# A change to a kernel

A Trainium2 kernel in raw Bass. Each change is traced through the code before it is run; then its result is given, and at the end why.

## The inputs

From the reference program:

~~~python
D_MODEL = 1024
BATCH = 1
SEQ = 128
DEPTH = 2
DEC_BATCH = 1
DEC_SEQ = 256
PAST_LEN = 128
GRID_W = 64
D_CONV = D_MODEL // 4
D_HYENA = D_MODEL // 4
D_ATTN = D_MODEL - D_CONV - D_HYENA
DIFF_DK = 64
N_HEADS = D_ATTN // (2 * DIFF_DK)
DIFF_DV = 2 * DIFF_DK
IN_COLS = 2 * D_CONV + 3 * D_HYENA + 3 * D_ATTN
CONV_WIDTH = 31
SHORT_WIDTH = 3
HYENA_ORDER = 2
HYENA_EMB = 17
HYENA_BANDS = (HYENA_EMB - 1) // 2
HYENA_HIDDEN = 64
HYENA_MIN_DECAY = math.log(1e-2) / 1.5
HYENA_MAX_DECAY = math.log(1e-2) / 0.3
N_EXPERTS = 64
TOP_K = 8
N_GROUPS = 8
TOPK_GROUPS = 4
GROUP_SCORE_TOP = 2
D_EXPERT = 256
D_SHARED = 256
ROUTED_SCALE = 2.5
EXPERT_BLOCK = 128
Q_BLOCK = 128
ROPE_BASE = 10000.0
EPS = 1e-6
N_MOD = 6
kernel_name = 'diff_hymba_flow_step'
~~~

The reference program's inputs, by name, type and shape:

~~~text
x_prompt: float32 [1, 128, 1024]
x_sample: float32 [1, 256, 1024]
cache_k: float32 [1, 2, 4, 128, 128]
cache_v: float32 [1, 2, 4, 128, 128]
c: float32 [1, 1024]
c_ctx: float32 [1024]
w_mod: float32 [2, 1024, 6144]
b_mod: float32 [2, 6144]
g_pre_mix: float32 [2, 1024]
g_post_mix: float32 [2, 1024]
g_pre_ffn: float32 [2, 1024]
g_post_ffn: float32 [2, 1024]
w_in: float32 [2, 1024, 2816]
w_out: float32 [2, 1024, 1024]
conv_w: float32 [2, 31, 256]
conv_b: float32 [2, 256]
conv_ln_g: float32 [2, 256]
conv_ln_b: float32 [2, 256]
hy_short_w: float32 [2, 3, 768]
hy_short_b: float32 [2, 768]
hy_w1: float32 [2, 17, 64]
hy_b1: float32 [2, 64]
hy_w2: float32 [2, 64, 64]
hy_b2: float32 [2, 64]
hy_freq: float32 [2, 64]
hy_w3: float32 [2, 64, 1024]
hy_bias: float32 [2, 2, 256]
lam_q1: float32 [2, 64]
lam_k1: float32 [2, 64]
lam_q2: float32 [2, 64]
lam_k2: float32 [2, 64]
subln_g: float32 [2, 128]
router_w: float32 [2, 1024, 64]
router_b: float32 [2, 64]
exp_w_gate: float32 [2, 64, 1024, 256]
exp_w_up: float32 [2, 64, 1024, 256]
exp_w_down: float32 [2, 64, 256, 1024]
sh_w_gate: float32 [2, 1024, 256]
sh_w_up: float32 [2, 1024, 256]
sh_w_down: float32 [2, 256, 1024]
~~~

## The kernel

This version passes the check below. Parts that the changes do not touch are left out, as marked.

~~~python
import math
from contextlib import ExitStack
import concourse.bass as bass
from concourse import mybir
F32 = mybir.dt.float32
F32R = mybir.dt.float32r
ALU = mybir.AluOpType
ACT = mybir.ActivationFunctionType
AX = mybir.AxisListType.X
P = 128
DM = 1024
KD = DM // P
DEPTH = 2
NT = 3
TOK = NT * P
# ... lines 16 to 23 left out
NE = 64
DE = 256
# ... lines 26 to 31 left out
NPC = 6
BIG = 1.0e30
REPL = -3.0e38
# ... lines 35 to 63 left out
    def do(self, ins, sem):
        self.sig(ins, sem)
        self.wait(sem)
def build(nc, I, O):
    lam_init = [0.8 - 0.6 * math.exp(-0.3 * l) for l in range(DEPTH)]
    with ExitStack() as ctx:
        def sb(name, shape, dt=F32, c=ctx):
            return c.enter_context(nc.sbuf_tensor(name, shape, dt))
        X = sb("X", [P, NT, DM])
        with ExitStack() as ht:
            HT = sb("HT", [P, KD, TOK], c=ht)
        YH = sb("YH", [P, DM], F32R)
        YL = sb("YL", [P, DM], F32R)
        SCAT = sb("SCAT", [P, 2, TOK], F32R)
        sb("unused", [P, KD * TOK - 2 * DM - 2 * TOK])
        RING = sb("RING", [P, SLOTS * CHW])
        GROW = sb("GROW", [P, 2, DM])
# ... lines 81 to 88 left out
        SCR = sb("SCR", [P, 1088])
        RSM = sb("RSM", [P, 200])
        NRD = sb("NRD", [P, 1], mybir.dt.int32)
        IDX = sb("IDX", [P, 2], mybir.dt.int32)
        h_rows = nc.dram_tensor("h_rows", [TOK, DM], F32, kind="Internal").ap()
        PASSED = sb("PASSED", [1, 32])
        with ExitStack() as mx:
# ... lines 96 to 102 left out
            KS = sb("KS", [P, NT, 2, 2, 256], c=mx)
            QT = sb("QT", [P, NH, TOK], c=mx)
            KT = sb("KT", [P, NH, 512], c=mx)
            VC = sb("VC", [P, NH, P], c=mx)
# ... lines 107 to 113 stand in the diff
            WDH = sb("WDH", [P, 2, 2, 512], F32R, c=me)
            WDL = sb("WDL", [P, 2, 2, 512], F32R, c=me)
            EH = sb("EH", [P, 2, KD, P], F32R, c=me)
            EL = sb("EL", [P, 2, KD, P], F32R, c=me)
            AH = sb("AH", [P, 2, P], F32R, c=me)
            AL = sb("AL", [P, 2, P], F32R, c=me)
            SEL_ = sb("SELT", [P, NT, P], F32R, c=me)
            RHE = sb("RHE", [P, NT, 4], F32R, c=me)
            RH = sb("RH", [P, NT, NE, 2], F32R, c=me)
        RS3 = SCR[:, 0:192].rearrange("p (t e) -> p t e", t=NT)
        SEL = SCR[:, 192:384].rearrange("p (t e) -> p t e", t=NT)
        MAX8 = SCR[:, 384:576].rearrange("p (t g e) -> p t g e", t=NT, g=8)
        WTOK = SCR[:, 576:768].rearrange("p (t e) -> p t e", t=NT)
        SELM = SCR[:, 768:960].rearrange("p (t e) -> p t e", t=NT)
        MSK = SCR[:, 960:1024]
        REP = SCR[:, 1024:1088]
        GSC = RSM[:, 0:24].rearrange("p (t g) -> p t g", t=NT)
        CM1 = RSM[:, 24:88].rearrange("p (i j) -> p i j", i=8)
        CM2 = RSM[:, 88:152].rearrange("p (i j) -> p i j", i=8)
        RNK, PEN, TOP = RSM[:, 152:160], RSM[:, 160:168], RSM[:, 168:176]
        SUM = RSM[:, 176:178]
# ... lines 135 to 142 stand in the diff
            return CST[0:rows, a:b]
        def par(name, rows=P):
            a, b = PAR[name]
            return PR[0:rows, a:b]
        ident = cst("ident")
# ... lines 148 to 171 left out
        def piece(q, b):
            if q < 4:
                ks = slice(2 * q, 2 * q + 2)
# ... lines 175 to 185 left out
        class Mix:
            def __init__(self, l):
# ... lines 188 to 191 left out
                self.pe_piece = sem(f"pe_piece_{l}")
# ... lines 193 to 221 left out
                self.a_y = sem(f"a_y_{l}")
                self.y_ready = sem(f"y_ready_{l}")
                self.sc_done = sem(f"sc_done_{l}")
        mixes = [Mix(l) for l in range(DEPTH)]
        (pe_hid, pe_filt, pe_spec, mod_used, mod_half, pe_mod, pe_grow, pe_hT, pe_u, pe_ztr, pe_zspec, pe_conv, pe_ln, pe_qk,
         pe_S, pe_PT, pe_O, pe_OT, pe_y, pe_rt, pe_tk, pe_pos) = map(sem, (
# ... lines 228 to 234 left out
        (d_cond, d_fr, d_arg, d_filt, d_mod, d_ms, d_xn, d_hT, d_u, d_cv, d_sc, d_rope, d_ln, d_zs, d_gate,
         d_max, d_P, d_oms, d_on, d_yms, d_x, d_rt, d_tk, d_pos, d_res, d_lam) = map(sem, (
# ... lines 237 to 240 left out
        K_FILT, K_MOD, K_AU, K_DU, K_CV, K_SC, K_ROPE, K_LN, K_ZS, K_GATE, K_P, K_RT, K_POS = (
# ... lines 242 to 254 left out
        def _(sp):
# ... lines 256 to 281 left out
            def routed(m, l, e, b, before):
                sp.wait_ge(m.w_split, (NPC - 1) * before)
                sp.wait_ge(m.w_split4, before)
# ... lines 285 to 288 left out
            for l in range(DEPTH):
# ... lines 290 to 308 left out
                for t in range(NT):
                    sp.wait_ge(a_tk, 3 * l + t + 1)
                    sp.wait_ge(d_tk, 3 * l + t + 1)
                    sp.dma_start(h_rows[t * P:(t + 1) * P], HTOK[:, t, :]).then_inc(m.h_out, 16)
                routed(m, l, 1, 0, 1)
                sp.wait_ge(d_pos, K_POS * (l + 1))
# ... lines 315 to 320 left out
                with sp.If(rounds > 1):
                    with sp.Fori(1, rounds) as r:
                        with sp.Fori(0, NE // 2) as i:
                            routed(m, l, 2 * i, 1, r * NE + 2 * i)
                            routed(m, l, 2 * i + 1, 0, r * NE + (2 * i + 1))
                sp.wait_ge(m.w_split, rounds * (NE * (NPC - 1)) + (NPC - 1))
                sp.wait_ge(m.w_split4, rounds * NE + 1)
# ... lines 328 to 336 left out
        def _(pool):
# ... lines 338 to 342 left out
            def mixture_pool(l):
# ... lines 344 to 349 left out
                def split(E, b):
                    after(m.w_round, NPC * E + (NPC + 5))
                    src, high, low = piece(4, b)
                    nc.gpsimd.tensor_tensor(low, src, high.bitcast(F32), ALU.subtract).then_inc(m.w_split4, 1)
                def select(E, e, free=True):
# ... lines 355 to 360 left out
                    for t in range(NT):
                        nc.gpsimd.tensor_scalar(SEL_[:, t, :], cst("iota")[:, 0:P], PCOL[:, t:t + 1], None,
                                                ALU.is_equal).then_inc(m.p_sel, 1)
# ... lines 364 to 369 left out
                def step(E, e, b, prev=True, nxt=True, nxt2=True):
                    if nxt2:
                        select(E + 2, e + 2)
                    if prev:
                        after(m.sc_done, E - 1)
                    after(m.d_list, E + 1)
                    nc.gpsimd.tensor_scalar(SCAT[:, b, :], cst("iota"), LST[:, b, 3:4], None, ALU.is_equal).then_inc(m.p_scat, 1)
                    if nxt2:
                        gather(E + 2, b)
                    if nxt:
                        split(E + 1, b)
                def a_round(E0, first):
                    if first:
                        split(E0 - 1, 0)
                    select(E0, 0, free=not first)
                    if first:
                        pool.wait_ge(m.h_out, 16 * NT)
                    gather(E0, 0, free=not first)
                    select(E0 + 1, 1)
                    gather(E0 + 1, 1, free=not first)
                    split(E0, 1)
                    step(E0, 0, 0, prev=False)
                    step(E0 + 1, 1, 1, prev=False)
                    with pool.Fori(1, NE // 2 - 1) as i:
                        step(2 * i + E0, 2 * i, 0)
                        step(2 * i + (E0 + 1), 2 * i + 1, 1)
                    step(E0 + (NE - 2), NE - 2, 0, nxt2=False)
                    step(E0 + (NE - 1), NE - 1, 1, nxt=False, nxt2=False)
                    after(m.sc_done, E0 + NE)
                pool.wait_ge(d_pos, K_POS * (l + 1))
                rounds = pool.value_load(NRD[0:1, 0:1], min_val=1, max_val=NT)
                a_round(0, True)
                with pool.If(rounds > 1):
                    with pool.Fori(1, rounds) as r:
                        nc.gpsimd.tensor_scalar(POS, POS, -float(P), None, ALU.add).then_inc(m.p_shift, 1)
                        after(m.p_shift, r)
                        a_round(NE * r, False)
# ... lines 407 to 419 left out
        def _(pe):
# ... lines 421 to 427 left out
            def mod_chunk(l, i):
# ... lines 429 to 433 left out
                sec, part = divmod(i, 2)
                for hf in range(2):
                    if part == 0 and sec > 0:
                        pe.wait_ge(a_mod, 12 * l + 2 * sec - 1 + hf)
                    for c in range(4):
                        mm = nc.tensor.matmul(PS[hf][0:2, :], COND[:, 4 * part + c, :], w[:, c, hf * 512:(hf + 1) * 512],
                                              start=(part == 0 and c == 0), stop=(part == 1 and c == 3))
                    if hf == 0:
                        if part == 1:
                            mm.then_inc(mod_half, 1)
                mm.then_inc(mod_used, 1)
                if part == 0 and sec > 0:
                    mod_columns(l, sec - 1)
            def spectra(l, q):
# ... lines 448 to 451 left out
                for part, f in ((0, FA), (1, FB)):
                    if q == 0:
                        w = cst("cf1" if part == 0 else "sf1")
                        mm = nc.tensor.matmul(PS[b + part][:, :], w, f[:, 0, :], start=True, stop=True)
                    else:
                        w = cst("cf2" if part == 0 else "sf2").rearrange("p (t f) -> p t f", t=2)
                        for t in range(2):
                            mm = nc.tensor.matmul(PS[b + part][:, :], w[:, t, (q - 1) * P:q * P], f[:, 1 + t, :],
                                                  start=(t == 0), stop=(t == 1))
                mm.then_inc(pe_spec, 1)
            def gate_rows(l, r):
                for cond in range(2):
                    if cond == 1:
                        pe.wait_ge(a_grow, 4 * (2 * l + r) + 2)
                    for k in range(KD):
                        mm = nc.tensor.matmul(PS[6 + k // 4][:, (k % 4) * P:(k % 4 + 1) * P],
                                              GC[:, r, k, cond:cond + 1].to_broadcast([P, P]), ident,
# ... lines 469 to 502 left out
            def split_down(m, E, hf):
                if hf == 0:
                    pe.wait_ge(m.w_split4, E + 2)
                else:
                    pe.wait_ge(m.w_split, (NPC - 1) * E + 2 * (NPC - 1))
            def mixture_pe(l):
                m = mixes[l]
                for t in range(NT):
                    pe.wait_ge(m.sh_el, t + 1)
                    if t == 0:
                        pe.wait_ge(a_rt, l + 1)
                    for q in range(4):
# ... lines 515 to 530 stand in the diff
                    mm.then_inc(m.sh_at, 1)
                    pe.wait_ge(m.sh_al, t + 1)
                    if t == 0:
                        pe.wait_ge(a_tk, 3 * (l + 1))
                        pe.wait_ge(d_tk, 3 * (l + 1))
                    for hf in range(2):
# ... lines 537 to 542 stand in the diff
                        pe.wait_ge(m.rows_in[b], n)
                    else:
                        pe.wait_ge(m.a_eh, 2 * E + 1)
                        pe.wait_ge(m.d_el, 2 * E + 1)
                    for c in range(4):
                        k = 4 * h + c
                        mm = nc.tensor.transpose(PS[7][:, c * P:(c + 1) * P], XG[:, b, k * P:(k + 1) * P], ident)
                    mm.then_inc(m.pe_rows, 1)
                def lists(E):
                    pe.wait_ge(m.p_sel, NT * E + NT)
# ... lines 553 to 569 stand in the diff
                        pe.wait_ge(m.w_split, (NPC - 1) * E + (NPC + q))
                        if q == 0 or (q == 2 and not nxt):
                            pe.wait_ge(m.a_eh, 2 * E + (q // 2 + 1))
                            pe.wait_ge(m.d_el, 2 * E + (q // 2 + 1))
# ... lines 574 to 588 stand in the diff
                    else:
                        pe.wait_ge(m.y_ready, 2 * E)
                    if nxt2:
                        lists(E + 2)
                    pe.wait_ge(m.d_act, E + 1)
                    for j in range(2):
# ... lines 595 to 601 stand in the diff
                            pe.wait_ge(m.d_al, E + 1)
# ... lines 603 to 608 stand in the diff
                    lists(E0 + 1)
                    pe.wait_ge(m.d_list, E0 + 2)
                    rows(E0, 0, 0, 16 * half + 16)
                    rows(E0, 1, 0, None)
                    step(E0, 0, 16 * half + 16, prev=False)
                    step(E0 + 1, 1, 16 * half + 32)
                    with pe.Fori(1, NE // 2 - 1) as i:
                        step(2 * i + E0, 0, 16 * i + (16 * half + 16))
# ... lines 617 to 623 stand in the diff
                        a_round(NE * r, NE // 2 * r)
            for l in range(DEPTH):
                pe.wait_ge(const_in, 32)
                pe.wait_ge(par_in, 16 * (l + 1))
# ... lines 628 to 635 left out
                for t in range(NT):
# ... lines 637 to 639 left out
                    for half in range(2):
                        mm = nc.tensor.matmul(PS[b + half][:, :], HID[:, 4, t * P:(t + 1) * P],
                                              par("w3", 64)[:, half * 512:(half + 1) * 512], start=True, stop=True)
# ... lines 643 to 656 left out
                for n in range(10):
# ... lines 658 to 661 left out
                    w = RING[:, (i % SLOTS) * CHW + (n % 4) * DM:(i % SLOTS) * CHW + (n % 4 + 1) * DM].rearrange(
# ... lines 663 to 679 left out
                for c in range(2):
                    mm = nc.tensor.matmul(PS[6][:, 0:TOK], cst("mean"), CN[:, c, :], start=(c == 0), stop=(c == 1))
# ... lines 682 to 694 left out
                    mm = nc.tensor.matmul(PS[6][:, 0:TOK], cst("mean"), SG[:, c, :], start=(c == 0), stop=(c == 1))
# ... lines 696 to 804 left out
        def _(act):
            own = Own(act)
            sc = nc.scalar
            def grow(l, r):
                g = GROW[:, :, :].rearrange("t c (q k) -> t c k q", k=KD)
                for cond in range(2):
                    act.wait_ge(pe_grow, 2 * (2 * l + r) + cond + 1)
                    for b in range(2):
                        own.sig(sc.activation(g[:, cond, 4 * b:4 * b + 4, :],
                                              PS[6 + b][:, :].rearrange("t (k q) -> t k q", k=4), ACT.Copy), a_grow)
            def squares(l, r):
                if l + r > 0:
                    act.wait_ge(d_x, 6 * l + 3 * r)
                for t in range(NT):
                    own.wait(a_ss)
                    own.sig(sc.activation(SCR[:, 0:DM], X[:, t, :], ACT.Square, accum_out=ST[:, t:t + 1]), a_ss)
            def features(l, r):
                for k in range(KD):
                    act.wait_ge(pe_hT, 8 * (2 * l + r) + k + 1)
                    own.sig(sc.activation(HT[:, k, 0:P], PS[4 + k % 2][:, 0:P], ACT.Identity,
                                          bias=MODC[:, 3 * r, k, 0:1], scale=ASC[:, r, k, 0:1]), a_hT)
            def y_squares(l, r, ready):
                for t in range(NT):
                    for hf in range(2):
                        ready(t, hf)
                        own.sig(sc.activation(SCR[:, 0:512], PS[2 * t + hf][:, :], ACT.Square,
                                              accum_out=ST[:, 6 + 2 * t + hf:7 + 2 * t + hf]), a_yss)
                        own.wait(a_yss)
            def mixture_act(l):
# ... lines 834 to 836 left out
                def rnd(q, b):
                    src, high, _ = piece(q, b)
                    sc.activation(high, src, ACT.Copy).then_inc(m.w_round, 1)
                def tokens(t):
                    if t == 2:
                        act.wait_ge(m.sh_gu, 1)
                    sc.activation(EH[:, t % 2, :, :], HT[:, :, t * P:(t + 1) * P], ACT.Copy).then_inc(m.sh_eh, 1)
# ... lines 844 to 848 left out
                for n in range(6):
                    if n % 2 == 0:
                        act.wait_ge(pe_tk, 6 * l + n + 1)
                        own.sig(sc.activation(HTOK[:, n // 2, 0:512], PS[n][:, :], ACT.Copy), a_tk)
                    if n < 4:
                        rnd(2 + n, 0)
# ... lines 855 to 863 stand in the diff
                        tokens(2)
                    act.wait_ge(m.sh_at, t + 1)
                    if t > 0:
                        act.wait_ge(m.sh_dn, t)
                    sc.activation(AH[:, :, :].rearrange("p j s -> p (j s)"), PS[7][:, 0:DE], ACT.Copy).then_inc(m.sh_ah, 1)
                rounds = act.value_load(NRD[0:1, 0:1], min_val=1, max_val=NT)
                def rows(E, h, b):
                    act.wait_ge(m.pe_rows, 2 * E + (h + 1))
                    sc.activation(EH[:, b, 4 * h:4 * h + 4, :].rearrange("p k s -> p (k s)"), PS[7][:, :],
                                  ACT.Copy).then_inc(m.a_eh, 1)
                def step(E, b, raw_n, prev=True, nxt=True):
# ... lines 875 to 895 stand in the diff
                    raws(1, 48 * half + 48)
                    for q in range(NPC):
                        rnd(q, 1)
# ... lines 899 to 905 stand in the diff
                    step(E0 + (NE - 2), 0, 48 * half + (48 * (NE // 2 - 1) + 96))
                    step(E0 + (NE - 1), 1, None, nxt=False)
                    act.wait_ge(m.sc_done, E0 + NE)
                act.wait_ge(m.sh_dn, NT)
                a_round(0, 0)
                with act.If(rounds > 1):
                    with act.Fori(1, rounds) as r:
                        a_round(NE * r, NE // 2 * r)
            act.wait_ge(const_in, 32)
            own.sig(sc.activation(COND[:, :, :].rearrange("p k c -> p (k c)"), cst("cond"), ACT.Sigmoid), a_cond)
            for l in range(DEPTH):
                act.wait_ge(par_in, 16 * (l + 1))
                squares(l, 0)
                for n in range(2):
                    act.wait_ge(d_arg, 8 * l + 4 * (n + 1))
                    own.sig(sc.activation(HID[:, 3 + n, :], HID[:, 2, :], ACT.Sin, scale=2 * math.pi), a_hid)
                act.wait_ge(d_fr, 5 * (l + 1))
                own.sig(sc.activation(ST[:, 34:36], ST[:, 32:34], ACT.Exp), a_lam)
                def mod_rows(sec):
                    for hf in range(2):
# ... lines 926 to 929 left out
                        sc.activation(MROW[:, sec % 2, hf * 512:(hf + 1) * 512], PS[hf][0:2, :], ACT.Copy).then_inc(a_mod, 1)
                mod_rows(0)
                mod_rows(1)
                for q in range(NT):
                    act.wait_ge(pe_spec, NT * l + q + 1)
                    for part in range(2):
                        own.sig(sc.activation(KS[:, q, part, :, :].rearrange("p o n -> p (o n)"),
                                              PS[2 + 2 * (q % 2) + part][:, :], ACT.Copy), a_spec)
# ... lines 938 to 945 left out
                for n in range(19):
# ... lines 947 to 949 left out
                    if n < 4:
                        own.sig(sc.activation(SG[:, n // 2, :], PS[n % 6][:, 0:TOK], ACT.Sigmoid), a_u)
                    elif n < 10:
                        own.sig(sc.activation(RW[:, n - 4, 1:1 + P], PS[n % 6][:, 0:P], ACT.Copy), a_u)
                        own.sig(sc.activation(RW[:, n - 4, 2 + P:2 + P + 256], PS[n % 6][:, P:TOK], ACT.Copy), a_u)
                    else:
                        c, t = divmod(n - 10, 3)
                        if n == 10:
                            act.wait_ge(pe_spec, NT * (l + 1))
                        own.sig(sc.activation(QKV[:, t, 512 * c:512 * (c + 1)], PS[n % 6][:, :], ACT.Copy), a_u)
                for h in range(NH):
                    act.wait_ge(pe_qk, 8 * l + 2 * h + 1)
                    own.sig(sc.activation(QT[:, h, :], PS[(2 * h) % 4][:, 0:TOK], ACT.Copy), a_qk)
# ... lines 963 to 978 left out
                for i in range(NUN + 2):
# ... lines 980 to 989 left out
                    if 1 <= i <= NUN:
# ... lines 991 to 993 left out
                        own.sig(sc.activation(PT[:, u % 2, 0:kn * P], PS[4][:, 0:kn * P], ACT.Copy), a_PT)
                        act.wait_ge(pe_O, NUN * l + u + 1)
                        own.wait(a_oss)
                        own.sig(sc.activation(SCR[:, 0:P], PS[5][:, 0:P], ACT.Square,
                                              accum_out=ST[:, 56 + u % 2:57 + u % 2]), a_oss)
                    if i >= 2:
# ... lines 1000 to 1002 left out
                        own.sig(sc.activation(YT[:, 4 + h, t * P:(t + 1) * P], PS[6][:, 0:P], ACT.Identity,
                                              scale=ST[:, 38:39]), a_OT)
                own.wait(a_oss)
                def y_ready(t, hf):
                    act.wait_ge(pe_y, 6 * l + 3 * hf + t + 1)
                y_squares(l, 0, y_ready)
# ... lines 1009 to 1012 left out
                own.sig(sc.activation(RS3, PS[6][:, 0:NT * NE].rearrange("p (t e) -> p t e", t=NT), ACT.Sigmoid), a_rt)
# ... lines 1014 to 1019 left out
        def _(dve):
# ... lines 1021 to 1023 left out
            def normalise(l, r):
                dve.wait_ge(a_ss, 3 * (2 * l + r + 1))
                do(v.tensor_scalar(ST[:, 3:6], ST[:, 0:3], 1.0 / DM, EPS, ALU.mult, ALU.add), d_ms)
# ... lines 1027 to 1029 left out
            def features(l, r):
                for k in range(KD):
                    dve.wait_ge(pe_hT, 8 * (2 * l + r) + k + 1)
                    sig(v.tensor_scalar(HT[:, k, P:TOK], PS[k % 4][:, P:TOK], ASC[:, r, k, 1:2], MODC[:, 3 * r, k, 1:2],
                                        ALU.mult, ALU.add), d_hT)
            def residual(l, r):
                dve.wait_ge(a_yss, 12 * l + 6 * (r + 1))
                s = ST[:, 6:12].rearrange("p (t h) -> p t h", h=2)
                do(v.tensor_tensor(ST[:, 18:21], s[:, :, 0], s[:, :, 1], ALU.add), d_yms)
                do(v.tensor_scalar(ST[:, 12:15], ST[:, 18:21], 1.0 / DM, EPS, ALU.mult, ALU.add), d_yms)
                dve.wait_ge(p_pow, K_POW * l + POW[f"y{r}"])
                dve.wait_ge(a_grow, 4 * (2 * l + r + 1))
                for t in range(NT):
                    c = 0 if t == 0 else 1
                    for hf in range(2):
                        cols = slice(hf * 512, (hf + 1) * 512)
                        do(v.scalar_tensor_tensor(out=SCR[:, cols], in0=PS[2 * t + hf][:, :], scalar=ST[:, 15 + t:16 + t],
# ... lines 1047 to 1080 stand in the diff
                    do(v.tensor_copy(RH[:, c, :, 0], w), d_pos)
                    do(v.tensor_tensor(RH[:, c, :, 1], w, RH[:, c, :, 0].bitcast(F32), ALU.subtract), d_pos)
                    do(v.tensor_copy(RHE[:, c, 2:3], cst("tokid")[:, c:c + 1]), d_pos)
                    do(v.tensor_scalar(RHE[:, c, 3:4], cst("tokid")[:, c:c + 1], 0.0, None, ALU.mult), d_pos)
                dve.wait_ge(pe_pos, l + 1)
                before = PS[7][:, 0:NT * NE].rearrange("p (t e) -> p t e", t=NT)
                do(v.scalar_tensor_tensor(out=POS, in0=before, scalar=256.0, in1=SELM, op0=ALU.mult, op1=ALU.mult), d_pos)
                do(v.tensor_tensor(POS, POS, SELM, ALU.add), d_pos)
                do(v.tensor_scalar(POS, POS, -1.0, None, ALU.add), d_pos)
                do(v.tensor_reduce(RSM[:, 190:191], PS[7][:, NT * NE:(NT + 1) * NE], AX, ALU.max), d_pos)
                do(v.tensor_scalar(RSM[:, 191:192], RSM[:, 190:191], P / 256.0, 1.0, ALU.is_gt, ALU.add), d_pos)
                do(v.tensor_scalar(RSM[:, 192:193], RSM[:, 190:191], 2 * P / 256.0, RSM[:, 191:192], ALU.is_gt, ALU.add), d_pos)
                do(v.tensor_copy(NRD[:, :], RSM[:, 192:193]), d_pos)
            def mixture_dve(l):
                m = mixes[l]
                def split(n, q, b):
                    dve.wait_ge(m.w_round, n)
                    src, high, low = piece(q, b)
                    v.tensor_tensor(low, src, high.bitcast(F32), ALU.subtract).then_inc(m.w_split, 1)
                def tokens(t):
                    dve.wait_ge(m.sh_eh, t + 1)
                    v.tensor_tensor(EL[:, t % 2, :, :], HT[:, :, t * P:(t + 1) * P], EH[:, t % 2, :, :].bitcast(F32),
                                    ALU.subtract).then_inc(m.sh_el, 1)
                dve.wait_ge(kv_out, 32 * (l + 1))
                tokens(0)
                split(1, 0, 0)
                split(2, 1, 0)
                for t in range(NT):
                    dve.wait_ge(pe_tk, 6 * l + 2 * t + 2)
                    sig(v.tensor_copy(HTOK[:, t, 512:1024], PS[2 * t + 1][:, :]), d_tk)
# ... lines 1111 to 1119 stand in the diff
                    v.tensor_tensor(ACTV, PS[6][:, DE:2 * DE], ACTV, ALU.mult).then_inc(m.sh_act, 1)
                    if t == 0:
                        tokens(2)
# ... lines 1123 to 1128 stand in the diff
                    high, low = [x[:, b, 4 * h:4 * h + 4, :].rearrange("p k s -> p (k s)") for x in (EH, EL)]
                    v.tensor_tensor(low, PS[7][:, :], high.bitcast(F32), ALU.subtract).then_inc(m.d_el, 1)
                def lst(E, b, old=True):
                    dve.wait_ge(m.pe_list, E + 1)
# ... lines 1133 to 1135 left out
                    dve.wait_ge(m.d_lcp, E + 1)
                    v.tensor_tensor(LST[:, b, 0:1], LST[:, b, 1:2], LST[:, b, 2:3], ALU.add).then_inc(m.d_lw, 1)
                    v.tensor_copy(IDX[:, b:b + 1], LST[:, b, 3:4]).then_inc(m.d_list, 1)
                def step(E, b, nxt=True, nxt2=True):
# ... lines 1140 to 1148 stand in the diff
                    dve.wait_ge(m.d_lw, E + 1)
                    dve.wait_ge(m.a_sig, E + 1)
                    v.scalar_tensor_tensor(out=ACTV, in0=PS[6][:, 0:DE], scalar=LST[:, b, 0:1], in1=SGM,
                                           op0=ALU.mult, op1=ALU.mult).then_inc(m.d_a1, 1)
                    dve.wait_ge(m.d_a1, E + 1)
                    v.tensor_tensor(ACTV, PS[6][:, DE:2 * DE], ACTV, ALU.mult).then_inc(m.d_act, 1)
                    nsplit(2)
                    dve.wait_ge(m.a_h, E + 1)
                    v.tensor_tensor(AL[:, :, :].rearrange("p j s -> p (j s)"), PS[7][:, 0:DE],
                                    AH[:, :, :].rearrange("p j s -> p (j s)").bitcast(F32), ALU.subtract).then_inc(m.d_al, 1)
                    if nxt2:
                        lst(E + 2, b)
# ... lines 1161 to 1168 stand in the diff
                        lst(E0 + e, e, old=not first)
                    for q in (0, 1, 2, 3, 5):
                        split(NPC * E0 + (NPC + q + 1), q, 1)
                    for h in range(2):
                        rows(E0, h, 0)
                    step(E0, 0)
                    step(E0 + 1, 1)
                    with dve.Fori(1, NE // 2 - 1) as i:
                        step(2 * i + E0, 0)
                        step(2 * i + (E0 + 1), 1)
                    step(E0 + (NE - 2), 0, nxt2=False)
                    step(E0 + (NE - 1), 1, nxt=False, nxt2=False)
                    dve.wait_ge(m.sc_done, E0 + NE)
                a_round(0, True)
                with dve.If(rounds > 1):
                    with dve.Fori(1, rounds) as r:
                        a_round(NE * r, False)
            dve.wait_ge(const_in, 32)
            dve.wait_ge(a_cond, 1)
            do(v.tensor_tensor(COND[:, :, :].rearrange("p k c -> p (k c)"), COND[:, :, :].rearrange("p k c -> p (k c)"),
                               cst("cond"), ALU.mult), d_cond)
            for l in range(DEPTH):
# ... lines 1191 to 1196 left out
                do(v.tensor_reduce(ST[:, 32:34], FW[:, 0:P].rearrange("p (a b) -> p a b", a=2), AX, ALU.add), d_fr)
                for n in range(2):
# ... lines 1199 to 1201 left out
                    do(v.tensor_scalar(HID[:, 0, :], PS[7][0:64, 0:TOK], FRS[:, 0:1], FRS[:, 1 + n:2 + n], ALU.mult, ALU.add), d_arg)
                    do(v.tensor_scalar(HID[:, 1, :], HID[:, 0, :], MAGIC, -MAGIC, ALU.add, ALU.add), d_arg)
                    do(v.tensor_tensor(HID[:, 2, :], HID[:, 0, :], HID[:, 1, :], ALU.subtract), d_arg)
                    do(v.tensor_scalar(HID[:, 2, :], HID[:, 2, :], 0.4999999, -0.4999999, ALU.min, ALU.max), d_arg)
                dve.wait_ge(a_lam, l + 1)
                do(v.tensor_scalar(ST[:, 36:37], ST[:, 34:35], ST[:, 35:36], lam_init[l], ALU.subtract, ALU.add), d_lam)
                win = cst("win").rearrange("p (t n) -> p t n", t=NT)
                win0 = cst("win0").rearrange("p (t n) -> p t n", t=NT)
                two = lambda ap: ap.rearrange("p (o n) -> p o n", o=2)
                for t in range(NT):
                    dve.wait_ge(pe_filt, NT * l + t + 1)
                    b = 2 + 2 * (t % 2)
                    sig(v.tensor_tensor(two(FW), two(PS[b][:, :]), win[:, t, :].unsqueeze(1).to_broadcast([P, 2, 256]), ALU.mult), d_filt)
                    do(v.tensor_tensor(two(BW), two(PS[b + 1][:, :]), win0[:, t, :].unsqueeze(1).to_broadcast([P, 2, 256]), ALU.mult), d_filt)
                    sig(v.tensor_tensor(FA[:, t, :], FW, BW, ALU.add), d_filt)
                    do(v.tensor_tensor(FB[:, t, :], FW, BW, ALU.subtract), d_filt)
                normalise(l, 0)
                dve.wait_ge(pe_mod, l + 1)
                do(v.tensor_tensor(MODC[:, :, :, :].rearrange("p s k c -> p (s k) c"),
                                   PS[6][:, 0:96].rearrange("p (s c) -> p s c", c=2),
                                   par("bmod").unsqueeze(2).to_broadcast([P, 48, 2]), ALU.add), d_mod)
                for r in range(2):
                    gpre = par(f"gpre{r + 1}").unsqueeze(2).to_broadcast([P, KD, 2])
                    gpost = par(f"gpost{r + 1}").unsqueeze(2).to_broadcast([P, KD, 2])
                    do(v.tensor_scalar(ASC[:, r, :, :], MODC[:, 3 * r + 1, :, :], 1.0, None, ALU.add), d_mod)
# ... lines 1227 to 1260 left out
                                sig(v.tensor_scalar(dst, src, sw[:, c, 0:1], par("sb")[:, c:c + 1], ALU.mult, ALU.add), d_sc)
# ... lines 1262 to 1456 left out
~~~

## The check

Each version is built for the chip and then run in the instruction-level simulator with its race detector on. The run must end, and the outputs must be finite and agree with the reference within bounds. A version can fail by a data race, a semaphore race, a deadlock, NaN or inf, wrong values, a read of memory that it has not written, or a refusal by the build. The simulator fills memory that was never written with NaN and refuses most reads of bytes that still belong to an earlier tile.

## Change 1, to the kernel above

~~~diff
--- before.py
+++ after.py
@@ -107,7 +107,13 @@
             YS = sb("YS", [P, NT, 2, 256], c=mx)
             ON = sb("ON", [P, 2, P], c=mx)
         with ExitStack() as me:
-            HTOK = sb("HTOK", [P, NT, DM], c=me)
+            with ExitStack() as hs:
+                HTOK = sb("HTOK", [P, NT, DM], c=hs)
+            YH1 = sb("YH1", [P, DM], F32R, c=me)
+            YL1 = sb("YL1", [P, DM], F32R, c=me)
+            sb("unused1", [P, (NT - 2) * DM], c=me)
+            ACTV = sb("ACTV", [P, DE], c=me)[:, :]
+            SGM = sb("SGM", [P, DE], c=me)[:, :]
             XG = sb("XG", [P, 2, DM], c=me)
             WGH = sb("WGH", [P, KD, 512], F32R, c=me)
             WGL = sb("WGL", [P, KD, 512], F32R, c=me)
@@ -135,8 +141,7 @@
         LST = RSM[:, 180:188].rearrange("p (b c) -> p b c", b=2)
         PCOL = RSM[:, 194:197]
         POS = RS3
-        ACTV = SCR[:, 192:448]
-        SGM = SCR[:, 448:704]
+        YHb, YLb = (YH, YH1), (YL, YL1)
         PS = [ctx.enter_context(nc.psum_tensor(f"PS{i}", [P, 512], F32)) for i in range(8)]
         def cst(name, rows=P):
             a, b = CONST[name]
@@ -515,16 +520,6 @@
                         pe.wait_ge(m.w_split, q + 1)
                         mm = gate_up(m, q, t % 2)
                     mm.then_inc(m.sh_gu, 1)
-                    if t == 0:
-                        pe.wait_ge(d_rt, K_RT * (l + 1))
-                        for a in range(NT + 1):
-                            n = min(a + 1, NT)
-                            for c in range(n):
-                                w = cst("before") if c == a else cst("mean")
-                                mm = nc.tensor.matmul(PS[7][:, a * NE:(a + 1) * NE], w, SELM[:, c, :],
-                                                      start=(c == 0), stop=(c == n - 1))
-                        mm.then_inc(pe_pos, 1)
-                        pe.wait_ge(d_pos, K_POS * (l + 1))
                     pe.wait_ge(m.sh_act, t + 1)
                     for j in range(2):
                         mm = nc.tensor.transpose(PS[7][:, j * P:(j + 1) * P], ACTV.rearrange("p (q j) -> p j q", j=2)[:, j, :], ident)
@@ -537,6 +532,15 @@
                         split_down(m, -1, hf)
                         mm = down(hf, PS[2 * t + hf][:, :])
                     mm.then_inc(m.sh_dn, 1)
+                pe.wait_ge(d_rt, K_RT * (l + 1))
+                for a in range(NT + 1):
+                    n = min(a + 1, NT)
+                    for c in range(n):
+                        w = cst("before") if c == a else cst("mean")
+                        mm = nc.tensor.matmul(PS[7][:, a * NE:(a + 1) * NE], w, SELM[:, c, :],
+                                              start=(c == 0), stop=(c == n - 1))
+                mm.then_inc(pe_pos, 1)
+                pe.wait_ge(d_pos, K_POS * (l + 1))
                 rounds = pe.value_load(NRD[0:1, 0:1], min_val=1, max_val=NT)
                 def rows(E, h, b, n):
                     if h == 0:
@@ -553,17 +557,17 @@
                     for t in range(NT):
                         mm = nc.tensor.matmul(PS[7][:, 256:260], SEL_[:, t, :], RHE[:, t, :], start=(t == 0), stop=(t == NT - 1))
                     mm.then_inc(m.pe_list, 1)
-                def scatter(E, b, tiles):
-                    if 0 in tiles:
+                def scatter(E, b, parts):
+                    if 0 in parts:
                         pe.wait_ge(m.y_ready, 2 * E + 2)
                         pe.wait_ge(m.p_scat, E + 1)
-                    for t in tiles:
-                        for hf in range(2):
-                            cols = slice(hf * 512, (hf + 1) * 512)
-                            w = SCAT[:, b, t * P:(t + 1) * P]
-                            nc.tensor.matmul(PS[2 * t + hf][:, :], w, YH[:, cols], start=False, stop=False, skip_group_check=True)
-                            mm = nc.tensor.matmul(PS[2 * t + hf][:, :], w, YL[:, cols], start=False, stop=True, skip_group_check=True)
-                    if NT - 1 in tiles:
+                    for part in parts:
+                        t, hf = divmod(part, 2)
+                        cols = slice(hf * 512, (hf + 1) * 512)
+                        w = SCAT[:, b, t * P:(t + 1) * P]
+                        nc.tensor.matmul(PS[part][:, :], w, YHb[b][:, cols], start=False, stop=False, skip_group_check=True)
+                        mm = nc.tensor.matmul(PS[part][:, :], w, YLb[b][:, cols], start=False, stop=True, skip_group_check=True)
+                    if 5 in parts:
                         mm.then_inc(m.sc_done, 1)
                 def step(E, b, n, prev=True, nxt=True, nxt2=True):
                     for q in range(4):
@@ -574,15 +578,15 @@
                         if q == 0 and prev:
                             pe.wait_ge(m.y_ready, 2 * E - 1)
                         gate_up(m, q, b).then_inc(m.pe_piece, 1)
-                        if q == 0 and nxt:
+                        if q == 1 and nxt:
                             pe.wait_ge(m.a_eh, 2 * E + 2)
                             pe.wait_ge(m.d_el, 2 * E + 2)
                             if prev:
                                 pe.wait_ge(m.y_ready, 2 * E)
-                        if q in (0, 2) and nxt:
-                            rows(E + 1, q // 2, 1 - b, n)
+                        if q in (1, 2) and nxt:
+                            rows(E + 1, q - 1, 1 - b, n)
                     if prev:
-                        scatter(E - 1, 1 - b, (0, 1))
+                        scatter(E - 1, 1 - b, (0, 1, 2))
                     if nxt:
                         pe.wait_ge(m.a_eh, 2 * E + 4)
                         pe.wait_ge(m.d_el, 2 * E + 4)
@@ -595,7 +599,7 @@
                         mm = nc.tensor.transpose(PS[7][:, j * P:(j + 1) * P], ACTV.rearrange("p (q j) -> p j q", j=2)[:, j, :], ident)
                     mm.then_inc(m.pe_at, 1)
                     if prev:
-                        scatter(E - 1, 1 - b, (2,))
+                        scatter(E - 1, 1 - b, (3, 4))
                     for hf in range(2):
                         split_down(m, E, hf)
                         if hf == 0:
@@ -603,6 +607,8 @@
                         if hf == 1 and nxt2:
                             pe.wait_ge(m.d_list, E + 3)
                         down(hf, PS[6 + hf][:, :]).then_inc(m.pe_piece, 1)
+                    if prev:
+                        scatter(E - 1, 1 - b, (5,))
                 def a_round(E0, half):
                     lists(E0)
                     pe.wait_ge(m.d_list, E0 + 1)
@@ -617,7 +623,7 @@
                         step(2 * i + (E0 + 1), 1, 16 * i + (16 * half + 32))
                     step(E0 + (NE - 2), 0, 16 * half + 8 * NE, nxt2=False)
                     step(E0 + (NE - 1), 1, None, nxt=False, nxt2=False)
-                    scatter(E0 + (NE - 1), 1, (0, 1, 2))
+                    scatter(E0 + (NE - 1), 1, range(6))
                 a_round(0, 0)
                 with pe.If(rounds > 1):
                     with pe.Fori(1, rounds) as r:
@@ -855,9 +861,7 @@
                 tokens(1)
                 for t in range(NT):
                     act.wait_ge(m.sh_gu, t + 1)
-                    if t == 0:
-                        act.wait_ge(d_pos, K_POS * (l + 1))
-                    else:
+                    if t > 0:
                         act.wait_ge(m.sh_a1, t)
                     sc.activation(SGM, PS[6][:, 0:DE], ACT.Sigmoid).then_inc(m.sh_sig, 1)
                     if t == 0:
@@ -875,21 +879,23 @@
                     for q in range(4):
                         if nxt and q == 0:
                             raws(b, raw_n)
-                        if q in (0, 3) and nxt:
-                            rows(E + 1, q // 3, 1 - b)
-                        if q == 3 or nxt:
-                            act.wait_ge(m.pe_piece, NPC * E + (q + 1))
                         if q == 3:
+                            if nxt:
+                                rows(E + 1, 1, 1 - b)
+                            act.wait_ge(m.pe_piece, NPC * E + 4)
                             sc.activation(SGM, PS[6][:, 0:DE], ACT.Sigmoid).then_inc(m.a_sig, 1)
                         if nxt:
+                            if q == 1:
+                                rows(E + 1, 0, 1 - b)
+                            act.wait_ge(m.pe_piece, NPC * E + (q + 1))
                             rnd(q, b)
                     act.wait_ge(m.pe_at, E + 1)
                     sc.activation(AH[:, :, :].rearrange("p j s -> p (j s)"), PS[7][:, 0:DE], ACT.Copy).then_inc(m.a_h, 1)
                     for hf in range(2):
                         act.wait_ge(m.pe_piece, NPC * E + (5 + hf))
                         if hf == 0 and prev:
-                            act.wait_ge(m.sc_done, E)
-                        sc.activation(YH[:, hf * 512:(hf + 1) * 512], PS[6 + hf][:, :], ACT.Copy).then_inc(m.a_y, 1)
+                            act.wait_ge(m.sc_done, E - 1)
+                        sc.activation(YHb[b][:, hf * 512:(hf + 1) * 512], PS[6 + hf][:, :], ACT.Copy).then_inc(m.a_y, 1)
                         if nxt:
                             rnd(4 + hf, b)
                 def a_round(E0, half):
@@ -899,7 +905,7 @@
                     for h in range(2):
                         rows(E0, h, 0)
                     step(E0, 0, 48 * half + 96, prev=False)
-                    step(E0 + 1, 1, 48 * half + 96)
+                    step(E0 + 1, 1, 48 * half + 96, prev=False)
                     with act.Fori(1, NE // 2 - 1) as i:
                         step(2 * i + E0, 0, 48 * i + (48 * half + 96))
                         step(2 * i + (E0 + 1), 1, 48 * i + (48 * half + 96))
@@ -1047,34 +1053,34 @@
                                                   in1=GROW[:, c, cols], op0=ALU.mult, op1=ALU.mult), d_res)
                         ins = v.tensor_tensor(X[:, t, cols], X[:, t, cols], SCR[:, cols], ALU.add)
                         do(ins, d_x if hf == 1 else d_res)
-            def route():
+            def scores():
                 do(v.tensor_tensor(SEL, RS3, par("rb").unsqueeze(1).to_broadcast([P, NT, NE]), ALU.add), d_rt)
                 for t in range(NT):
                     for g in range(8):
                         sig(v.max(MAX8[:, t, g, :], SEL[:, t, 8 * g:8 * g + 8]), d_rt)
                 own.wait(d_rt)
                 do(v.tensor_tensor(GSC, MAX8[:, :, :, 0], MAX8[:, :, :, 1], ALU.add), d_rt)
-                for t in range(NT):
-                    gj = GSC[:, t, :].unsqueeze(1).to_broadcast([P, 8, 8])
-                    gi = GSC[:, t, :].unsqueeze(2).to_broadcast([P, 8, 8])
-                    do(v.tensor_tensor(CM1, gj, gi, ALU.is_gt), d_rt)
-                    do(v.tensor_tensor(CM2, gj, gi, ALU.is_equal), d_rt)
-                    do(v.tensor_tensor(CM2, CM2, cst("tri").rearrange("p (i j) -> p i j", i=8), ALU.mult), d_rt)
-                    do(v.tensor_tensor(CM1, CM1, CM2, ALU.add), d_rt)
-                    do(v.tensor_reduce(RNK, CM1, AX, ALU.add), d_rt)
-                    do(v.tensor_scalar(RNK, RNK, 4.0, None, ALU.is_lt), d_rt)
-                    do(v.tensor_scalar(PEN, RNK, BIG, -BIG, ALU.mult, ALU.add), d_rt)
-                    msk = MSK.rearrange("p (g e) -> p g e", g=8)
-                    sel = SEL[:, t, :].rearrange("p (g e) -> p g e", g=8)
-                    do(v.tensor_tensor(msk, sel, RNK.unsqueeze(2).to_broadcast([P, 8, 8]), ALU.mult), d_rt)
-                    do(v.tensor_tensor(msk, msk, PEN.unsqueeze(2).to_broadcast([P, 8, 8]), ALU.add), d_rt)
-                    do(v.max(TOP, MSK), d_rt)
-                    do(v.match_replace(REP, TOP, MSK, REPL), d_rt)
-                    do(v.tensor_scalar(SELM[:, t, :], REP, REPL, None, ALU.is_equal), d_rt)
-                    do(v.tensor_tensor(WTOK[:, t, :], RS3[:, t, :], SELM[:, t, :], ALU.mult), d_rt)
-                    do(v.tensor_reduce(SUM[:, 0:1], WTOK[:, t, :], AX, ALU.add), d_rt)
-                    do(v.reciprocal(SUM[:, 1:2], SUM[:, 0:1]), d_rt)
-                    do(v.tensor_scalar(WTOK[:, t, :], WTOK[:, t, :], SUM[:, 1:2], 2.5, ALU.mult, ALU.mult), d_rt)
+            def route(t):
+                gj = GSC[:, t, :].unsqueeze(1).to_broadcast([P, 8, 8])
+                gi = GSC[:, t, :].unsqueeze(2).to_broadcast([P, 8, 8])
+                do(v.tensor_tensor(CM1, gj, gi, ALU.is_gt), d_rt)
+                do(v.tensor_tensor(CM2, gj, gi, ALU.is_equal), d_rt)
+                do(v.tensor_tensor(CM2, CM2, cst("tri").rearrange("p (i j) -> p i j", i=8), ALU.mult), d_rt)
+                do(v.tensor_tensor(CM1, CM1, CM2, ALU.add), d_rt)
+                do(v.tensor_reduce(RNK, CM1, AX, ALU.add), d_rt)
+                do(v.tensor_scalar(RNK, RNK, 4.0, None, ALU.is_lt), d_rt)
+                do(v.tensor_scalar(PEN, RNK, BIG, -BIG, ALU.mult, ALU.add), d_rt)
+                msk = MSK.rearrange("p (g e) -> p g e", g=8)
+                sel = SEL[:, t, :].rearrange("p (g e) -> p g e", g=8)
+                do(v.tensor_tensor(msk, sel, RNK.unsqueeze(2).to_broadcast([P, 8, 8]), ALU.mult), d_rt)
+                do(v.tensor_tensor(msk, msk, PEN.unsqueeze(2).to_broadcast([P, 8, 8]), ALU.add), d_rt)
+                do(v.max(TOP, MSK), d_rt)
+                do(v.match_replace(REP, TOP, MSK, REPL), d_rt)
+                do(v.tensor_scalar(SELM[:, t, :], REP, REPL, None, ALU.is_equal), d_rt)
+                do(v.tensor_tensor(WTOK[:, t, :], RS3[:, t, :], SELM[:, t, :], ALU.mult), d_rt)
+                do(v.tensor_reduce(SUM[:, 0:1], WTOK[:, t, :], AX, ALU.add), d_rt)
+                do(v.reciprocal(SUM[:, 1:2], SUM[:, 0:1]), d_rt)
+                do(v.tensor_scalar(WTOK[:, t, :], WTOK[:, t, :], SUM[:, 1:2], 2.5, ALU.mult, ALU.mult), d_rt)
             def slots(l):
                 for c in range(NT):
                     w = WTOK[:, c, :]
@@ -1111,9 +1117,9 @@
                     split(3 + t + t // 2, 2 + t + t // 2, 0)
                 tokens(1)
                 dve.wait_ge(a_rt, l + 1)
-                route()
-                slots(l)
+                scores()
                 for t in range(NT):
+                    route(t)
                     dve.wait_ge(m.sh_sig, t + 1)
                     v.tensor_tensor(ACTV, PS[6][:, 0:DE], SGM, ALU.mult).then_inc(m.sh_a1, 1)
                     dve.wait_ge(m.sh_a1, t + 1)
@@ -1123,6 +1129,7 @@
                     dve.wait_ge(m.sh_ah, t + 1)
                     v.tensor_tensor(AL[:, :, :].rearrange("p j s -> p (j s)"), PS[7][:, 0:DE],
                                     AH[:, :, :].rearrange("p j s -> p (j s)").bitcast(F32), ALU.subtract).then_inc(m.sh_al, 1)
+                slots(l)
                 rounds = dve.value_load(NRD[0:1, 0:1], min_val=1, max_val=NT)
                 def rows(E, h, b):
                     dve.wait_ge(m.a_eh, 2 * E + (h + 1))
@@ -1140,9 +1147,9 @@
                     def nsplit(q):
                         if nxt:
                             split(NPC * E + (2 * NPC + q + 1), q, b)
+                    nsplit(0)
                     if nxt:
                         rows(E + 1, 0, 1 - b)
-                    nsplit(0)
                     nsplit(1)
                     if nxt:
                         rows(E + 1, 1, 1 - b)
@@ -1161,8 +1168,8 @@
                     nsplit(3)
                     for hf in range(2):
                         dve.wait_ge(m.a_y, 2 * E + (hf + 1))
-                        v.tensor_tensor(YL[:, hf * 512:(hf + 1) * 512], PS[6 + hf][:, :],
-                                        YH[:, hf * 512:(hf + 1) * 512].bitcast(F32), ALU.subtract).then_inc(m.y_ready, 1)
+                        v.tensor_tensor(YLb[b][:, hf * 512:(hf + 1) * 512], PS[6 + hf][:, :],
+                                        YHb[b][:, hf * 512:(hf + 1) * 512].bitcast(F32), ALU.subtract).then_inc(m.y_ready, 1)
                     nsplit(5)
                 def a_round(E0, first):
                     for e in range(2):
~~~

### Trace

1. The hunks, in the diff's order.
- Allocation: HTOK goes in an inner stack `hs`. YH1, YL1, `unused1`, ACTV and SGM become SBUF tensors of `me`.
- Views: ACTV and SGM leave SCR, and `YHb`, `YLb` are added.
- PE shared phase: the position matmuls into PS[7], `pe_pos` and two waits move from t == 0 to after the loop.
- PE `scatter`: it takes parts 0 to 5 (banks PS[0..5]) and reads YHb[b], YLb[b].
- PE `step`: rows move to q 1 and 2, and scatters become (0,1,2), (3,4), (5). The round ends with `range(6)`.
- ACT shared phase: the `d_pos` wait at t == 0 is removed.
- ACT `step`: row order changes, the `sc_done` wait becomes E - 1, YHb[b] is written, and `prev=False` is passed for E0 + 1.
- DVE: `route` is split into `scores` and `route(t)`, `slots` comes after the loop, `nsplit(0)` comes before rows, and YLb[b] is written.

2. Overlay. HTOK is 3 * 1024 floats. YH1 + YL1 + unused1 = 1024 + 1024 + 1024 = 3072, so ACTV starts exactly at HTOK's end and YH1 covers HTOK tile 0. Can the DMA from HTOK into h_rows still be reading when ACT writes YH1? YH1 is first written in step E = 1. That needs the gathered rows of expert 1. Pool gathers only after `pool.wait_ge(m.h_out, 16 * NT)`, and PE takes XG after `rows_in`. The DMA is finished by then. In the next layer HTOK is written by ACT and DVE after both waited `m.sc_done` at E0 + NE, so PE's reads of YH1 are over. The overlay closes. `me` grows by 512 floats, 2 KiB per partition; the total cannot be formed because allocation lines are left out.

3. ACTV and SGM. Who writes them first? ACT writes SGM by the Sigmoid after `sh_gu`. DVE writes ACTV after `sh_sig`. PE transposes ACTV after `sh_act`. Since they no longer share bytes with SEL, MAX8 or WTOK at SCR 192:704, `route(1)` between the shared tiles damages nothing. Each `route(t)` reads GSC, SEL and RS3; POS, which is RS3, is first overwritten in `slots`, after route(2).

4. Position matmuls. PS[7] holds the activation transposes of t = 2. PE waited `m.sh_al` at 3 before `down`, so both readers are done when PE writes PS[7][:, 0:256]. `d_rt` still receives the same number of increments, and SELM is complete at K_RT * (l + 1). Is there a cycle? DVE reaches `slots` after AL of t = 2. Its wait for `pe_pos` needs PE past `down` of t = 2, which needs `sh_al` 3, already given. PE then waits `d_pos`, which `slots` gives. No cycle.

5. The `d_pos` wait that left with the block. NRD is written by DVE: `do(v.tensor_copy(NRD[:, :], RSM[:, 192:193]), d_pos)`, the last line of `slots`. Its readers are SP, Pool, PE, DVE and ACT.
- SP: `sp.wait_ge(d_pos, K_POS * (l + 1))` is kept.
- Pool: the same wait stands directly before its `value_load`.
- PE: the wait is moved with the block and stands before its `value_load`.
- DVE: `do` waits on its own copy before the `value_load`.
- ACT: the only printed wait was at t == 0, and the diff deletes it: `-                        act.wait_ge(d_pos, K_POS * (l + 1))`.

6. Does another ACT wait order the read? The ACT sequence at t = 2 is: wait `sh_gu` 3, wait `sh_a1` 2, Sigmoid, wait `sh_at` 3, wait `sh_dn` 2, AH copy with `sh_ah`, then `rounds = act.value_load(NRD[0:1, 0:1], min_val=1, max_val=NT)`. All lines from the AH copy to the load are printed. `sh_at` 3 comes from PE's transposes, behind `sh_act` 3, which DVE issues before `slots`. `sh_dn` 2 belongs to tile t = 1. `act.wait_ge(m.sh_dn, NT)` comes after the load, and `sh_dn` 3 is itself raised before the position matmuls, so it would not cover the write either.

7. Actual order. DVE's NRD copy needs AL of t = 2 (after `sh_ah` 3, raised by the ACT instruction just in front of the load), then RH/RHE copies for three tiles, `pe_pos`, and seven further vector operations, each waited on. PE adds the `down` matmuls and ten position matmuls. ACT's load meets no wait after `sh_dn` 2. So in layer 0 the load comes well ahead of the write on practically every schedule. The read and the write of NRD[0:1] are on different engines and no semaphore path runs from the write to the read. The reverse path, from load to write, does not exist either: `sh_ah` is raised by the activation in front of the load. This is an unordered pair.

8. What else could report it? In layer 0 NRD holds bytes that nobody has written, so the same load is also a read of unwritten memory, and the loaded number lies outside 1 to NT if the fill pattern is taken as an integer. In layer 1 it would read the old count. Which report the simulator gives first for a register load is not fixed by the printed code.

9. PE row order. For E = 1: gate_up q 0 and 1 use EH k 0..3, covered by `a_eh` 3. Then `a_eh` 4, `d_el` 4 and `y_ready` 2 free PS[7], and rows(2, 0) follows. rows(2, 1) after q = 2 waits `a_eh` 5 and `d_el` 5. ACT takes piece 1, rounds q 0, then takes rows(2, 0), which PE issues after q 1. DVE splits q 0, then rows. Each wait is met by an earlier item on the other queue. A middle trip, E = 30, has the same offsets.

10. Double-buffered YH. ACT in step E waits `sc_done` ≥ E - 1, that is scatters 0 to E - 2 complete; the buffer of parity b was last read by scatter E - 2. For E = 2 it waits 1, scatter 0. E = 0 and 1 skip it, and in a later round the previous `sc_done` E0 + NE covers them. At E = 63 it waits 62. DVE's YL write follows `a_y`. Part 5 raises `sc_done` last in PE's order, once per expert, and `range(6)` ends the round. `start=False` adds into PS[0..5] as before. These close.

11. Weighing. One fault is found, certain in structure: ACT's `value_load` of NRD has no order against DVE's write now that the t == 0 `d_pos` wait is removed and `slots` comes after the loop. The race detector is forecast to name the unordered read and write. A report of unwritten memory or of a value out of range is the alternative, from the same load. The YH overlay, the scatter parts and the row reordering hold.

Verdict before the run: it fails with a data race (chance of passing: 4 in 100).

### Result

The version deadlocked.

~~~text
DeadlockException: Deadlock detected!
simulate(): machine quiescent with 41 timeline(s) still parked — deadlock:
  core 0 I-117: parked on SemWait { wait: SyncWait { sync_type: semaphore, id: 112, ant_name: Some("w_split4_0"), wait_mode: sem_ge_imm, wait_value: Some(1), wait_reg: None }, receive_overhead_ns: 0 }
  core 0 I-2324: parked on SemWait { wait: SyncWait { sync_type: semaphore, id: 112, ant_name: Some("w_split4_0"), wait_mode: sem_ge_imm, wait_value: Some(1), wait_reg: None }, receive_overhead_ns: 29 }
  core 0 I-453: parked on SemWait { wait: SyncWait { sync_type: semaphore, id: 250, ant_name: Some("d_pos"), wait_mode: sem_ge_imm, wait_value: Some(19), wait_reg: None }, receive_overhead_ns: 8 }
  core 0 I-6485: parked on SemWait { wait: SyncWait { sync_type: semaphore, id: 116, ant_name: Some("sh_gu_0"), wait_mode: sem_ge_imm, wait_value: Some(2), wait_reg: None }, receive_overhead_ns: 4 }
  core 0 I-8814: parked on SemWait { wait: SyncWait { sync_
~~~

## Trying a fix

The printed part of the message, cut inside the fifth entry, shows waits on w_split4_0 for 1, d_pos for 19 and sh_gu_0 for 2. PE's `split_down(m, -1, 0)` needs w_split4 1 before it can finish tile 0; SP's `routed` needs it too. Pool supplies it in `a_round(0, True)`, behind `pool.wait_ge(d_pos, K_POS * (l + 1))`. The change moved `slots(l)` behind the shared loop, so `d_pos` needs tile 2, hence PE past tile 0: a cycle. ACT needs PE's second `sh_gu`. Pool must split the shared piece first, because that restores progress and keeps `slots` late. A `kv_out` wait is put in front of that split as a caution. Step 5's deleted ACT wait is a separate fault, so `d_pos` must precede ACT's NRD load.

~~~diff
--- before.py
+++ after.py
@@ -385,6 +385,4 @@
                         split(E + 1, b)
                 def a_round(E0, first):
-                    if first:
-                        split(E0 - 1, 0)
                     select(E0, 0, free=not first)
                     if first:
@@ -402,4 +400,6 @@
                     step(E0 + (NE - 1), NE - 1, 1, nxt=False, nxt2=False)
                     after(m.sc_done, E0 + NE)
+                pool.wait_ge(kv_out, 32 * (l + 1))
+                split(-1, 0)
                 pool.wait_ge(d_pos, K_POS * (l + 1))
                 rounds = pool.value_load(NRD[0:1, 0:1], min_val=1, max_val=NT)
@@ -871,4 +871,5 @@
                         act.wait_ge(m.sh_dn, t)
                     sc.activation(AH[:, :, :].rearrange("p j s -> p (j s)"), PS[7][:, 0:DE], ACT.Copy).then_inc(m.sh_ah, 1)
+                act.wait_ge(d_pos, K_POS * (l + 1))
                 rounds = act.value_load(NRD[0:1, 0:1], min_val=1, max_val=NT)
                 def rows(E, h, b):
~~~

The early split needs only `w_round` 5, which ACT raises before the shared loop, so w_split4 reaches 1 and PE can finish all three tiles. DVE then runs `slots`, and ACT has already raised its last `sh_ah` before the new `d_pos` wait, so no cycle returns. Counts and space stay unchanged. The risks are an unseen order on the bytes Pool now writes earlier, and a hidden fault in the reordered expert steps. Chance of passing: 80 in 100.

The patched version passed the check.

The pass confirms that the cycle is gone and that the added waits bring no new one; the patched version was not run on a chip. It cures the fault and keeps `slots` late. The forecast's "needs only `w_round` 5" passes over the patch's own `pool.wait_ge(kv_out, 32 * (l + 1))`, which stands in front of the split.

## Why change 1 failed

The rule comes from the code: a wait cannot end if its increment stands, through other queues, behind that same wait. Before the change the position matmuls stood ahead of `split_down`, and `slots` ahead of the shared loop, so the position count came first. A chip would hang too, as the Trainium skill's page on debugging hangs lists unsatisfiable semaphore waits as a cause (not run).

The trace in hindsight. Step 4 failed. It closed with "`down` of t = 2, which needs `sh_al` 3, already given" and passed over the line between, `split_down(m, -1, hf)`. Step 5 noted that Pool's `d_pos` wait "stands directly before its `value_load`" and asked only about NRD, not about what Pool issues behind that wait. The printed `if first: split(E0 - 1, 0)` inside `a_round` would have shown the cycle.

The missing order on NRD in steps 5 to 7 is real in the code, and the patched version supplies it with a wait before ACT's load. In the failing version, though, ACT parks in the shared loop and never reaches that load. Step 7's claim that the load comes well ahead of the write on practically every schedule is therefore false, as is step 11's ranking.

Step 7 also miscounts: the position matmuls are 1 + 2 + 3 + 3 = 9, and six operations, not seven, stand between the `pe_pos` wait and the NRD copy.

To carry over. When the producer of a count is moved later in its queue, list every engine waiting on that count and everything it issues behind the wait, then check that nothing the producer now stands behind needs one of those increments, directly or through other queues.
